# A change to a kernel

A Trainium2 kernel in raw Bass. Each change is traced through the code before it is run; then its result is given, and at the end why.

## The inputs

From the reference program:

~~~python
D_MODEL = 1024
BATCH = 1
SEQ = 1024
DEPTH = 1
CHUNK = 64
Q_BLOCK = 128
SB_HEAD_DIM = 64
SB_WIDTH = D_MODEL // 2
SB_HEADS = SB_WIDTH // SB_HEAD_DIM
GLA_HEADS = 4
GLA_K_WIDTH = D_MODEL // 4
GLA_V_WIDTH = D_MODEL // 2
GLA_KEY_DIM = GLA_K_WIDTH // GLA_HEADS
GLA_VAL_DIM = GLA_V_WIDTH // GLA_HEADS
GLA_RANK = 16
GLA_GATE_TEMP = 16.0
N_BRANCH = 2
EPS = 1e-6
IN_SPLITS = (SB_WIDTH, SB_WIDTH, SB_WIDTH, SB_WIDTH,
             GLA_K_WIDTH, GLA_K_WIDTH, GLA_V_WIDTH, GLA_V_WIDTH,
             GLA_RANK,
             D_MODEL, D_MODEL)
N_IN = 4 * SB_WIDTH + 2 * GLA_K_WIDTH + 2 * GLA_V_WIDTH + GLA_RANK + N_BRANCH * D_MODEL
kernel_name = "stickbreak_gla_gated_hybrid"
_drawn_inputs = setup_inputs
def setup_inputs(seed: int = 0) -> dict:
    key = jax.random.key(seed)
    ks = jax.random.split(key, 12)
    f32 = jnp.float32
    x = jax.random.normal(ks[0], (BATCH, SEQ, D_MODEL), f32)
    g_pre = 1.0 + 0.02 * jax.random.normal(ks[1], (DEPTH, D_MODEL), f32)
    w_in = jax.random.normal(ks[2], (DEPTH, D_MODEL, N_IN), f32) * D_MODEL ** -0.5
    b_gate = 0.01 * jax.random.normal(ks[3], (DEPTH, N_BRANCH * D_MODEL), f32)
    w_alpha_up = jax.random.normal(ks[4], (DEPTH, GLA_RANK, GLA_K_WIDTH), f32) * GLA_RANK ** -0.5
    b_alpha_up = 0.01 * jax.random.normal(ks[5], (DEPTH, GLA_K_WIDTH), f32)
    g_gla_norm = 1.0 + 0.02 * jax.random.normal(ks[6], (DEPTH, GLA_VAL_DIM), f32)
    w_o_sb = jax.random.normal(ks[7], (DEPTH, SB_WIDTH, D_MODEL), f32) * SB_WIDTH ** -0.5
    w_o_gla = jax.random.normal(ks[8], (DEPTH, GLA_V_WIDTH, D_MODEL), f32) * GLA_V_WIDTH ** -0.5
    w_out = jax.random.normal(ks[9], (DEPTH, D_MODEL, D_MODEL), f32) * D_MODEL ** -0.5
    g_final = 1.0 + 0.02 * jax.random.normal(ks[10], (D_MODEL,), f32)
    return {"x": x, "g_pre": g_pre, "w_in": w_in, "b_gate": b_gate,
            "w_alpha_up": w_alpha_up, "b_alpha_up": b_alpha_up, "g_gla_norm": g_gla_norm,
            "w_o_sb": w_o_sb, "w_o_gla": w_o_gla, "w_out": w_out, "g_final": g_final}
def setup_inputs(seed=0):
    import zlib
    import numpy as np
    out = dict(_drawn_inputs(seed))
    spreads = {}
    factors = {'g_pre': 3.721,
     'b_gate': 28.864,
     'b_alpha_up': 24.25,
     'g_gla_norm': 23.582,
     'g_final': 8.487}
    for name, (base, spread) in spreads.items():
        noise = np.random.default_rng([zlib.crc32(name.encode()), seed]).standard_normal(out[name].shape)
        drawn = base * np.exp(spread * noise) if base else spread * noise
        out[name] = __import__('jax').numpy.asarray(drawn.astype(out[name].dtype))
    for name, factor in factors.items():
        out[name] = (out[name] * factor).astype(out[name].dtype)
    return out
~~~

## The kernel

This version passes the check below. Parts that the changes do not touch are left out, as marked.

~~~python
from contextlib import ExitStack
import concourse.bass as bass
from concourse import mybir
ALU = mybir.AluOpType
ACT = mybir.ActivationFunctionType
F32 = mybir.dt.float32
F32R = mybir.dt.float32r
I32 = mybir.dt.int32
P = 128
HALF = 512
EPS = 1e-6
D = 1024
SEQ = 1024
SBW = D // 2
HD = 64
GKW = D // 4
GVW = D // 2
DV = 128
CH = 64
RANK = 16
KT = D // P
ST = SEQ // P
PAIRS = SBW // P
NCH = SEQ // CH
COL_Q, COL_K, COL_V, COL_Z = 0, SBW, 2 * SBW, 3 * SBW
COL_GQ = 4 * SBW
COL_GK = COL_GQ + GKW
COL_GV = COL_GK + GKW
COL_GZ = COL_GV + GVW
COL_LR = COL_GZ + GVW
COL_GA = COL_LR + RANK
COL_GB = COL_GA + D
MM_HALF = KT * 3
STEPS = 18
SHARE = [13, 12, 11, 11, 11, 11, 11, 12] + [8, 8, 8, 9, 9, 10, 12, 16] + [10, 10]
assert sum(SHARE) == 8 * MM_HALF
STACK_STEPS = (9, 14)
SECOND_STEPS = (1, 3)
assert sum(SHARE[:STACK_STEPS[0]]) >= 4 * MM_HALF and sum(SHARE[:STACK_STEPS[1]]) >= 6 * MM_HALF
def plan_projection():
    work = [(j, h, k, p) for j in range(4) for h in range(2) for k in range(KT) for p in range(3)]
    steps, at = [], 0
    for share in SHARE:
        steps.append(work[at:at + share])
        at += share
    return steps
def score_parts(keys):
    parts = 1 if keys <= HALF else 2
    return parts, keys // parts
def plan_rounds():
    rounds = []
    for step in range(STEPS):
        if step in (1, 2):
            rounds.append(("v", step, step - 1))
        if 1 <= step <= 16:
            unit = step - 1
            blocks = unit % 8 + 1
            for b in range(0, blocks, 4):
                rounds.append(("w", step, unit, b, min(4, blocks - b)))
    return rounds
BANKS = {"z0": 38, "v0": 40, "z1": 48, "k1": 50, "v1": 52, "z2": 56, "z3": 58}
BANKS_END = 60
V_UNITS = {"v0": 8, "v1": 4}
TILE_NO = {"z0": 19, "z1": 22, "k1": 23, "z2": 26, "z3": 27}
V_TILES = {"v0": (20, 21), "v1": (24, 25)}
def mix(name, items):
    total = (8 if name[0] == "v" else 2) * MM_HALF
    unit = total // V_UNITS.get(name, 2)
    cuts = sorted(set([at for _, at in items] + list(range(0, total + 1, unit))))
    events = []
    for a, b in zip(cuts, cuts[1:]):
        events += [ev for ev, at in items if at == a]
        events.append(("mm", name, a, b))
        if b % unit == 0:
            events.append(("ev", name, b // unit - 1))
    return events
def gla_events():
    return (
        mix("z0", [(("pre", 20), 0), (("pre", 21), 8), (("pre_lr",), 14)])
# ... lines 80 to 93 stand in the diff
PROD_BANK = (0, 1, 2, 3, 0, 2, 3)
Y_PARTS = {31: ((1, 0), (2, 0)), 32: ((3, 0), (4, 0)), 33: ((5, 0), (6, 0)), 34: ((7, 0), (7, 1)),
           35: ((1, 1), (2, 1)), 36: ((3, 1), (4, 1)), 37: ((5, 1), (6, 1))}
Y_LAST = 37
OP_STEPS = 9
WHOLE_PAIRS = 1
WHOLE_TILES = ((0, 1), (1, 1), (0, 0), (1, 0))
Y_SB_BANKS = 18
Y_BANKS = 32
def turn_numbers():
    numbers, at = {}, 0
    for ev in gla_events():
        if ev[0] in ("lrt", "kt", "out"):
            numbers[ev] = at
            at += 1
        elif ev[0] == "sc":
            numbers[ev] = at
            at += 2
    return numbers
TURN = turn_numbers()
ROUNDS = plan_rounds()
RPP = len(ROUNDS)
R0 = 2 * KT
LAST_ROUND = {r[2]: n for n, r in enumerate(ROUNDS) if r[0] == "w"}
def stickbreak_gla_hybrid(nc, x, g_pre, w_in, b_gate, w_alpha_up, b_alpha_up, g_gla_norm,
                          w_o_sb, w_o_gla, w_out, g_final, out):
    x_rows = x[0].rearrange("(t p) d -> t p d", p=P)
    out_rows = out[0].rearrange("(t p) d -> t p d", p=P)
    w_in_v = w_in[0].rearrange("(k p) c -> p k c", p=P)
    wo_sb_v = w_o_sb[0].rearrange("(k p) c -> p k c", p=P)
    wo_gla_v = w_o_gla[0].rearrange("(k p) c -> p k c", p=P)
    w_out_v = w_out[0].rearrange("(k p) c -> p k c", p=P)
    with ExitStack() as ctx:
        base = (nc.sbuf_base + 63) // 64 * 64
        K = 1024
        def at(name, kb, shape, dt=F32):
            return nc.alloc_sbuf_tensor_at(name, shape, dt, offset=base + int(kb * K))
        w_raw = at("w_raw", 0, [P, 2, KT, P])
        w_hi = at("w_hi", 8, [P, 2, KT, P], F32R)
        w_lo = at("w_lo", 16, [P, 2, KT, P], F32R)
        ident = at("ident", 24, [P, P])
        vec_rows = at("vec_rows", 25, [27, P])
        cols = at("cols", 25.5, [P, 27])
        scratch = at("scratch", 25.6875, [P, 1])
        stats = at("stats", 25.75, [P, 64])
        w_up = at("w_up", 27, [P, GKW])
        h_hi = at("h_hi", 28, [P, KT, SEQ], F32R)
        h_lo = at("h_lo", 60, [P, KT, SEQ], F32R)
        G = at("G", 92, [P, 8, SEQ])
        F = 124
        x_t = at("x_t", F, [P, ST, D])
        junk = at("junk", F + 32, [P, D])
        lr_raw = at("lr_raw", F + 80.5, [P, KT, RANK])
        lr_nat = at("lr_nat", F + 81, [P, ST, 2 * RANK])
        ramp = at("ramp", F + 38, [P, 3, P])
        w2_raw = at("w2_raw", 92, [P, KT, P])
        w2_hi = at("w2_hi", 96, [P, KT, P], F32R)
        w2_lo = at("w2_lo", 100, [P, KT, P], F32R)
        lr_p = at("lr_p", 26, [P, 256])
        wt_hi = [at("wt_hi0", 108, [P, 6, 256], F32R), at("wt_hi1", F + 8, [P, 8, 256], F32R)]
        wt_lo = [at("wt_lo0", 114, [P, 6, 256], F32R), at("wt_lo1", F + 16, [P, 8, 256], F32R)]
        stage_q = at("stage_q", F, [P, SEQ])
        stage_k = at("stage_k", F + 4, [P, SEQ])
        q_st = [at(f"q_st{e}", F + 24 + 4 * e, [P, SEQ], F32R) for e in range(2)]
        k_hi = [at(f"k_hi{e}", F + 32 + 4 * e, [P, SEQ], F32R) for e in range(2)]
        k_lo = [at(f"k_lo{e}", F + 40 + 4 * e, [P, SEQ], F32R) for e in range(2)]
        v_t = at("v_t", F + 48, [P, SEQ])
        v_st = at("v_st", F + 52, [P, 2, ST, P], F32R)
        surv = at("surv", F + 60, [P, 2, SEQ + 8])
        beta = at("beta", F + 68.125, [P, 2, SEQ])
        z_silu = at("z_silu", F + 76.25, [P, SEQ])
        diag = at("diag", 120, [P, SEQ])
        z_sig = at("z_sig", F + 80.25, [P, HALF])
        o_low = [at("o_low0", F + 82.25, [P, 256]), at("o_low1", 24.5, [P, 256])]
        reset = at("reset", F + 8, [P, SEQ])
        t12 = at("t12", F + 12, [P, 2, SEQ])
        t3 = at("t3", F + 20, [P, SEQ])
        q_dec = at("q_dec", F + 24, [P, SEQ])
        k_inv = at("k_inv", F + 28, [P, SEQ])
        k_end = at("k_end", F + 32, [P, ST, P])
        v_nat = at("v_nat", F + 36, [P, ST, 2 * DV])
        v_alt = at("v_alt", F + 4, [P, ST // 2, 2 * DV])
        state = at("state", F + 52, [P, NCH, DV])
        sT = at("sT", F + 68, [P, 2, ST, P])
# ... lines 178 to 180 left out
        vn_hi = at("vn_hi", 108, [P, KT, 2 * DV + 2 * RANK], F32R)
        vn_lo = [at("vn_lo0", 117, [P, KT // 2, 2 * DV], F32R), at("vn_lo1", F + 44, [P, KT // 2, 2 * DV], F32R)]
# ... lines 183 to 185 left out
        gate = at("gate", F + 72, [P, 2, SEQ])
# ... lines 187 to 228 left out
        def bank(name, n=1):
# ... lines 230 to 232 left out
        sc = bank("sc", 2)
        ob = [bank("ob0"), bank("ob1")]
        tr4 = [tr[0], tr[1], ob[0], ob[1]]
        first7 = [tr[0], tr[1], ob[0], ob[1], sc[:, 0:HALF], sc[:, HALF:2 * HALF], pj[1]]
        def v_rows(hp, b):
            if hp == 0:
                return v_nat[:, b, :]
            return v_alt[:, b, :] if b < ST // 2 else v_nat[:, b - ST // 2, :]
# ... lines 241 to 244 left out
        ring4 = [sc[:, 0:HALF], sc[:, HALF:2 * HALF], ob[0][:, :], ob[1][:, :]]
# ... lines 246 to 288 left out
        scored = sem("scored")
        oi_ready = sem("oi_ready")
        oi_sq = sem("oi_sq")
# ... lines 292 to 518 left out
        def _(pool):
# ... lines 520 to 541 left out
            pool.memset(sT[:, :, :, :], 0.0).then_inc(const_done, 1)
# ... lines 543 to 553 left out
        def _(pe):
# ... lines 555 to 613 left out
            def pair(i):
                plan = plan_projection()
                for step in range(STEPS):
                    if step < 16:
# ... lines 618 to 625 left out
                        for c in range(parts):
                            own, dst = slice(width * c, width * c + width), sc[:, HALF * c:HALF * c + width]
# ... lines 628 to 683 left out
            def value_product(name, m):
                t, k, p = m // MM_HALF, m % MM_HALF // 3, m % 3
                per = ST // V_UNITS[name]
                c = BANKS[name] + t // per
                if m == 0:
                    pe.wait_ge(lo_done, V_TILES[name][1] + 1)
                    pe.wait_ge(lr_split, 2)
                if m % (per * MM_HALF) == 0:
                    pe.wait_ge(proj_free, c - 1)
                width = 2 * DV + (2 * RANK if name == "v0" and p != 1 else 0)
                c0 = 256 * (t % per)
                moving = vn_lo[k // 4][:, k % 4, :] if p == 1 else vn_hi[:, k, 0:width]
                mm = pe.matmul(pj[c % 2][:, c0:c0 + width], (h_lo if p == 2 else h_hi)[:, k, P * t:P * t + P], moving,
                               start=(k == 0 and p == 0), stop=(k == KT - 1 and p == 2), skip_group_check=True)
                if m % (per * MM_HALF) == per * MM_HALF - 1:
                    mm.then_inc(proj_ready, 1)
            for ev in gla_events():
                kind = ev[0]
                if kind == "mm":
                    name = ev[1]
                    for m in range(ev[2], ev[3]):
                        if name[0] == "v":
                            value_product(name, m)
                        else:
                            h = m // MM_HALF
                            projection(TILE_NO[name], TILE_NO[name] % 2, BANKS[name] + h, h,
                                       (h, m % MM_HALF // 3, m % 3))
                elif kind == "lrt":
                    n = R3 + TURN[ev]
                    pe.wait_ge(proj_free, BANKS["v0"] + V_UNITS["v0"])
                    pe.wait_ge(tr_free, n - 1)
                    for g in range(2):
                        mm = pe.transpose(tr[n % 2][:, P * g:P * g + P],
                                          lr_nat[:, 4 * g:4 * g + 4, :].rearrange("p j r -> p (j r)"), ident[:, :])
                    mm.then_inc(tr_ready, 1)
                elif kind == "alpha":
                    hp = ev[1]
                    if hp == 0:
                        pe.wait_ge(up_loaded, 128)
                        pe.wait_ge(o_free, 2 + 8 * PAIRS)
                        pe.wait_ge(tr_free, R3 + TURN["lrt",] + 1)
                    else:
                        pe.wait_ge(oi_free, 4)
                    for j in range(4):
                        own = slice(2 * RANK * j, 2 * RANK * j + 2 * RANK)
                        pe.matmul(ring4[j][:, 0:256], w_up[own, P * hp:P * hp + P], lr_p[own, :],
                                  start=True, stop=True).then_inc(alpha_ready, 1)
                elif kind == "kt":
                    hp, r = ev[1:]
                    pe.wait_ge(dve_step, 7 * hp + 7)
                    turn(R3 + TURN[ev], t3[:, :], 4 * r)
                elif kind == "sc":
                    n = R3 + TURN[ev]
                    pe.wait_ge(tr_free, n)
                    for b in range(ST):
                        for e in range(2):
                            for cc in range(2):
                                s0 = P * b + CH * cc
                                mm = pe.matmul(tr[(n + e) % 2][CH * cc:CH * cc + CH, CH * b:CH * b + CH],
                                               k_inv[HD * e:HD * e + HD, s0:s0 + CH],
                                               q_dec[HD * e:HD * e + HD, s0:s0 + CH], start=True, stop=True,
                                               skip_group_check=True)
                            if b == ST - 1:
                                mm.then_inc(tr_ready, 1)
                elif kind == "kv":
                    hp = ev[1]
                    pe.wait_ge(alpha_free, 4 * hp + 4)
                    pe.wait_ge(tr_free, R3 + TURN["kt", hp, 1] + 1)
                    name = "v1" if hp else "v0"
                    pe.wait_ge(proj_free, BANKS[name] + V_UNITS[name])
                    for c in range(NCH - 1):
                        row, b = CH * (c % 2), c // 2
                        kvs = ring4[c % 2 + 2 * (b // 4)][:, P * (b % 4):P * (b % 4) + P]
                        for e in range(2):
                            mm = pe.matmul(kvs[HD * e:HD * e + HD, :], k_end[row:row + CH, b, HD * e:HD * e + HD],
                                           v_rows(hp, b)[row:row + CH, DV * e:DV * e + DV], start=True, stop=True,
                                           skip_group_check=True)
                        if c in (7, NCH - 2):
                            mm.then_inc(kv_ready, 1)
                elif kind == "o":
# ... lines 764 to 784 stand in the diff
                                                       q_dec[own, CH * c:CH * c + CH], state[own, c, :],
                                                       start=False, stop=(j == 3), skip_group_check=True)
                                    if j == 3 and h == 1:
                                        mm.then_inc(oi_ready, 1)
                elif kind == "gm":
                    for m in range(ev[1], ev[2]):
                        g, m = m // (2 * MM_HALF), m % (2 * MM_HALF)
                        if m == 0:
                            pe.wait_ge(lo_done, N4 + g + 1)
                        if g == 0 and m % MM_HALF == 0:
                            pe.wait_ge(proj_free, BANKS_END - 1 + m // MM_HALF)
                        gate_product((N4 + g) % 2, 2 * g, m)
                elif kind == "out":
                    hp, r = ev[1:]
                    pe.wait_ge(oi_free, 4 * hp + 4)
                    turn(R3 + TURN[ev], o_nat[hp][:, r // 2, :, :].rearrange("p b q -> p (b q)"), 4 * (r % 2))
            pe.wait_ge(oi_free, 8)
            def y_products(c, slot, side, br, h):
                for k in range(4):
                    for p in range(3):
                        mm = pe.matmul(ring4[c % 4], (w_lo if p == 2 else w_hi)[:, slot, 4 * side + k, :],
                                       (g_lo if p == 1 else g_hi)[:, G_SLOT[4 * br + k], HALF * h:HALF * h + HALF],
                                       start=(k == 0 and p == 0), stop=(k == 3 and p == 2))
                mm.then_inc(y_ready, 1)
            pe.wait_ge(lo_done, 31)
            for h in range(2):
                for br in range(2):
                    pe.wait_ge(gs_lo, 4 * br + 4)
                    y_products(2 * h + br, 0, br, br, h)
            for n, parts in Y_PARTS.items():
                pe.wait_ge(lo_done, n + 1)
                for side in range(2):
                    for h in range(2):
                        c = 4 * (n - 30) + 2 * side + h
                        if c < 8:
                            pe.wait_ge(y0_free, c - 3)
                        else:
                            pe.wait_ge(y_copied, c - 7)
                        y_products(c, n % 2, side, parts[side][1], h)
            b11 = (h_hi[:, 0:4, 0:HALF], h_lo[:, 0:4, 0:HALF])
            b21 = (h_hi[:, 4:8, 0:HALF], h_lo[:, 4:8, 0:HALF])
            b22 = (h_hi[:, 4:8, HALF:SEQ], h_lo[:, 4:8, HALF:SEQ])
            t1_op = (h_hi[:, 0:4, HALF:SEQ], h_lo[:, 0:4, HALF:SEQ])
            moving = [b11, (t2_op[0][:, :, :], t2_op[1][:, :, :]), t1_op, (t3_op[0][:, :, :], t3_op[1][:, :, :]), b21,
                      b22, (t4_op[0][:, :, :], t4_op[1][:, :, :])]
            T_LO = {1: 12, 2: 12, 3: 12, 6: 16}
            def gate_block(v, j):
                bank_of = gate_banks[v % 2][PROD_BANK[j]]
                if v == 0 and j in T_LO:
                    pe.wait_ge(t_lo, T_LO[j])
                if v == 0 and j == 0:
                    pe.wait_ge(gate_free, 6)
                if v == 0 and j in (2, 3):
                    pe.wait_ge(tr_free, R_END)
                if v == 1 and j < 4:
                    pe.wait_ge(y_copied, Y_BANKS - 4)
                if v >= 2 and j == 0:
                    pe.wait_ge(sig_a, 2 * (v - 2) + 1)
                if v >= 2 and j in (1, 2, 3):
                    pe.wait_ge(comb, 5 * (v - 2) + (1, 4, 5)[j - 1])
                if j == 4:
                    pe.wait_ge(p1_copied, v + 1)
                if j in (5, 6):
                    pe.wait_ge(comb, 5 * v + j - 3)
                pe.wait_ge(item_lo, NP * v + j + 1)
                for k in range(4):
                    for p in range(3):
                        mm = pe.matmul(bank_of, (gw_lo if p == 2 else gw_hi)[j][:, k, :], moving[j][p == 1][:, k, :],
                                       start=(j < 4 and k == 0 and p == 0), stop=(k == 3 and p == 2),
                                       skip_group_check=True)
                mm.then_inc(prod_done, 1)
            for v in range(NP):
                for j in range(NP):
                    gate_block(v, j)
            for c, (t, e) in enumerate(WHOLE_TILES):
                part = 1 - e
                if c == 0:
                    pe.wait_ge(comb, 5 * (NP - 1))
                    pe.wait_ge(sig_a, 2 * (NP - 1))
                if c >= 4:
# ... lines 865 to 886 left out
            def out_block(p, o):
# ... lines 888 to 899 left out
                for j in range(4):
                    for q in range(3):
                        mm = pe.matmul(bank_of, (om_lo if q == 2 else om_hi)[o][:, 3 - j, :],
                                       out_moving[o][q == 1][:, j, :], start=(o < 4 and j == 0 and q == 0),
                                       stop=(j == 3 and q == 2), skip_group_check=True)
# ... lines 905 to 910 left out
            def last_out_block(o, own=slice(0, HALF), spare=0):
# ... lines 912 to 917 left out
                for j in range(4):
                    for q in range(3):
                        mm = pe.matmul(bank_of[:, own], (om_lo if q == 2 else om_hi)[o][:, 3 - j, :],
                                       out_moving[o][q == 1][:, j, own],
                                       start=(o not in (4, 5) and j == 0 and q == 0), stop=(j == 3 and q == 2),
                                       skip_group_check=True)
# ... lines 924 to 929 left out
        def _(act):
# ... lines 931 to 996 left out
            def pair(i, last):
# ... lines 998 to 1000 left out
                for step in range(STEPS):
                    if step < 16:
# ... lines 1003 to 1005 left out
                        scores = sc[:, :].rearrange("p (c w) -> p c w", c=2)[:, 0:parts, 0:width]
# ... lines 1007 to 1048 left out
                            g = unit % 8 // 2
                            act.wait_ge(tr_ready, RPP * i + R0 + n + 1)
                            act.activation(wt_hi[g % 2][:, b0:b0 + nb, P * (unit % 2):P * (unit % 2) + P],
                                           tr[n % 2][:, 0:P * nb].rearrange("p (b q) -> p b q", q=P),
                                           ACT.Copy).then_inc(tr_act, 1)
            with act.Fori(0, PAIRS - 1) as i:
                pair(i, False)
            pair(PAIRS - 1, True)
            act.wait_ge(o_free, 2 + 8 * PAIRS)
            act.wait_ge(g_done, 8 * PAIRS)
            def gz_sigmoid(c, h):
                act.wait_ge(proj_ready, c + 1)
                act.wait_ge(proj_free, c)
                act.activation(gz_sig[:, :], pj[h][:, :], ACT.Sigmoid).then_inc(proj_act, 1)
            SLOT_DONE = {20: 38, 21: 38, 22: 38, 23: 40, 24: 48, 25: 48, 26: 50, 27: 52, 28: 58}
            def prefetch(n):
                if n in (20, 21, 24, 25):
                    act.wait_ge(raw_loaded[n % 2], 16 * loads_of(n))
                    act.wait_ge(proj_ready, SLOT_DONE[n])
                    act.activation(vn_hi[:, :, P * (n % 2):P * (n % 2) + P], w_raw[:, n % 2, :, :], ACT.Copy)\
                        .then_inc(hi_done, 1)
                else:
                    high_part(n, n % 2, loads_of(n), proj_ready, SLOT_DONE[n])
            def body_evacuate(name, u):
                c = BANKS[name] + u
                if name[0] == "z":
                    gz_sigmoid(c, u)
                elif name == "v0":
                    act.wait_ge(proj_ready, c + 1)
                    act.activation(v_nat[:, u, :], pj[c % 2][:, 0:2 * DV], ACT.Copy).then_inc(proj_act, 1)
                elif name == "v1":
                    stage(v_rows(1, 2 * u), c, 0, c % 2)
                else:
                    act.wait_ge(dve_step, 3)
                    stage(stage_q, c, u, u)
            def copy_round(n, dst):
                act.wait_ge(tr_ready, n + 1)
                act.activation(dst, tr[n % 2][:, 0:256].rearrange("p (b d) -> p b d", d=P), ACT.Copy)\
                    .then_inc(tr_act, 1)
            def split_g(k):
                act.activation(g_hi[:, G_SLOT[k], :], G[:, k, :], ACT.Copy).then_inc(gs_hi, 1)
            def gate_half(g, h):
                act.wait_ge(gate_ready, 2 * g + h + 1)
                act.activation(gate[:, g, HALF * h:HALF * h + HALF], pj[h][:, :], ACT.Sigmoid,
                               bias=cols[:, 8 + 8 * g:9 + 8 * g]).then_inc(gate_free, 1)
            def y_high(n, done_sem, done):
                act.wait_ge(half_loaded[n % 2], 16 * ((n - 28) // 2))
                high_part(n, n % 2, loads_of(n), done_sem, done)
            t1, t2 = t12[:, 0, :], t12[:, 1, :]
            for ev in gla_events():
                kind = ev[0]
                if kind == "pre":
                    prefetch(ev[1])
                elif kind == "pre_lr":
                    act.wait_ge(lr_loaded, 16)
                    act.activation(vn_hi[:, :, 2 * DV:2 * DV + RANK], lr_raw[:, :, :], ACT.Copy).then_inc(lr_split, 1)
                elif kind == "ev":
                    body_evacuate(ev[1], ev[2])
                elif kind == "alpha":
                    hp = ev[1]
                    for j in range(4):
                        act.wait_ge(alpha_ready, 4 * hp + j + 1)
                        act.activation(t1.rearrange("p (g j s) -> p j g s", g=2, j=4)[:, j, :, :],
                                       ring4[j][:, 0:256].rearrange("p (g s) -> p g s", g=2), ACT.Abs,
                                       bias=cols[:, 24 + hp:25 + hp]).then_inc(alpha_abs, 1)
                elif kind == "log1":
                    s0 = 5 * ev[1]
                    act.wait_ge(alpha_abs, 4 * ev[1] + 4)
                    act.activation(t1, t1, ACT.Exp, scale=-1.0).then_inc(act_step, 1)
                    act.wait_ge(act_step, s0 + 1)
                    act.activation(t1, t1, ACT.Ln, bias=1.0).then_inc(act_step, 1)
                elif kind == "log2":
                    act.wait_ge(dve_step, 7 * ev[1] + 2)
                    act.activation(t2, t1, ACT.Exp, scale=1.0 / 16).then_inc(act_step, 1)
                    act.activation(t3[:, :], t1, ACT.Exp, scale=-1.0 / 16).then_inc(act_step, 1)
                elif kind == "decay":
                    act.wait_ge(dve_step, 7 * ev[1] + 6)
                    act.activation(t2, t2, ACT.Exp, scale=1.0 / 16).then_inc(act_step, 1)
                elif kind == "kt":
                    copy_round(R3 + TURN[ev], k_end[:, 4 * ev[2]:4 * ev[2] + 2, :])
                elif kind == "oi":
                    for r in range(4):
                        n = 4 * ev[1] + r
                        act.wait_ge(oi_ready, n + 1)
                        if r >= 2:
                            act.wait_ge(oi_sum, n - 1)
                        act.activation(t3[:, HALF * (r % 2):HALF * (r % 2) + HALF], ring4[r], ACT.Square)\
                            .then_inc(oi_sq, 1)
                elif kind == "norm":
                    act.wait_ge(oi_sum, 4 * ev[1] + 4)
                    act.activation(stats[:, 32:48], stats[:, 16:32], ACT.Sqrt, bias=stats[:, 63:64],
                                   scale=1.0 / DV).then_inc(sq_done, 1)
                elif kind == "gate":
                    high_part(N4 + 1, (N4 + 1) % 2, loads_of(N4 + 1), proj_ready, BANKS_END)
                elif kind == "gev":
                    gate_half(0, ev[1])
                elif kind == "gs":
                    split_g(ev[1])
                elif kind == "y30":
                    y_high(30, gate_ready, 2)
            act.wait_ge(tr_free, R_END)
            for k in range(5, 8):
                split_g(k)
            a11, a12 = graw[:, 0, 0:4, :], graw[:, 0, 4:8, :]
            a21, a22 = graw[:, 1, 0:4, :], graw[:, 1, 4:8, :]
            item_src = [a11, s2t[:, :, :], a21, s3t[:, :, :], a12, s4t[:, :, :], a22]
            def wout_high(c):
                e, kk = c // 4, 2 * (c % 4)
                act.wait_ge(wout_loaded[c], 16)
                act.wait_ge(prod_done, NP * (NP - 1) + (4 if e else 2))
                act.activation(wout_hi[e][:, kk:kk + 2, :], wout_raw[c][:, :, :], ACT.Copy).then_inc(wout_h, 1)
            def split_m0(part):
                ks = slice(1, KT) if part == 0 else slice(0, 1)
                act.wait_ge(m_ready, 2)
                act.wait_ge(m_step, 3 * NP if part else 3 * (NP - 1))
                act.wait_ge(prod_done, NP * (NP - 1) + 2)
                act.activation(m_hi[0][:, ks, :], mT[:, ks, 0:P], ACT.Copy).then_inc(mt_hi, 1)
            gate_half(1, 0)
            gate_half(1, 1)
            y_high(31, gate_ready, 4)
            def copy_y(n, b):
                c = 4 * (n - 31) + b
                act.wait_ge(y_ready, c + 5)
                if c == 0:
                    act.wait_ge(m_ready, 2)
                if c >= 2:
                    act.wait_ge(y_stored[c % 2], 16 * (c // 2))
                act.activation(y_ring[:, c % 2, :], ring4[c % 4], ACT.Copy).then_inc(y_copied, 1)
            t1_hi = h_hi[:, 0:4, HALF:SEQ]
            def high_t(q, dst, src):
                act.wait_ge(t_raw, q)
                act.activation(dst, src, ACT.Copy).then_inc(t_hi, 1)
            def high_item(v, j):
                if j in (0, 4, 6):
                    act.wait_ge(graw_loaded, 32 * v + 32)
                else:
                    act.wait_ge(s_ready, 4 * v + (0, 3, 2, 1, 0, 4)[j])
                if v:
                    act.wait_ge(prod_done, NP * (v - 1) + j + 1)
                else:
                    act.wait_ge(y_ready, Y_SB_BANKS if j < 2 else Y_BANKS)
                    if j == 4:
                        act.wait_ge(lo_done, Y_LAST)
                act.activation(gw_hi[j][:, :, :], item_src[j], ACT.Copy).then_inc(item_hi, 1)
            for n in range(31, Y_LAST + 1):
                if n < Y_LAST:
                    y_high(n + 1, y_ready, 4 * (n - 30))
                k = n - 31
                copy_y(n, 0)
                if k < 4:
                    high_t(3 * k + 1, t3_op[0][:, k, :], tt[:, 2, :])
                elif n in (35, 36):
                    high_t(2 * n - 57, t4_op[0][:, 2 * n - 70, :], tt4[:, 0, :])
                copy_y(n, 1)
                if k < 4:
                    high_t(3 * k + 2, t1_hi[:, k, :], tt[:, 1, :])
                    high_t(3 * k + 3, t2_op[0][:, k, :], tt[:, 0, :])
                elif n in (35, 36):
                    high_t(2 * n - 56, t4_op[0][:, 2 * n - 69, :], tt4[:, 2, :])
                copy_y(n, 2)
                if n == Y_LAST:
                    high_item(0, 0)
                    high_item(0, 1)
                copy_y(n, 3)
            def finish_b(v):
                act.wait_ge(comb, 5 * v + 5)
                act.activation(gates2[:, 1, 0:HALF], gates2[:, 1, 0:HALF], ACT.Sigmoid,
# ... lines 1216 to 1369 left out
        def _(dve):
# ... lines 1371 to 1517 left out
            def body_evacuate(name, u):
# ... lines 1519 to 1523 left out
                elif name == "v0":
                    dve.wait_ge(proj_act, c + 1)
                    dve.tensor_copy(lr_nat[:, u, :], pj[c % 2][:, 2 * DV:2 * DV + 2 * RANK]).then_inc(proj_free, 1)
                elif name == "v1":
                    dve.wait_ge(proj_act, c + 1)
                    dve.tensor_copy(v_rows(1, 2 * u + 1), pj[c % 2][:, 256:HALF]).then_inc(proj_free, 1)
# ... lines 1530 to 1540 left out
            for ev in gla_events():
                kind = ev[0]
                if kind == "pre":
# ... lines 1544 to 1546 left out
                elif kind == "pre_lr":
                    dve.wait_ge(lr_split, 1)
                    dve.tensor_tensor(vn_hi[:, :, 2 * DV + RANK:2 * DV + 2 * RANK], lr_raw[:, :, :],
                                      vn_hi[:, :, 2 * DV:2 * DV + RANK].bitcast(F32), ALU.subtract)\
# ... lines 1551 to 1590 left out
                elif kind == "kt":
                    hp, r = ev[1:]
                    copy_round(R3 + TURN[ev], R3 + 2 * hp + r, k_end[:, 4 * r + 2:4 * r + 4, :])
                elif kind == "sc":
                    for e in range(2):
                        n = R3 + TURN[ev] + e
                        dve.wait_ge(tr_ready, n + 1)
                        for cc in range(2):
                            own = slice(CH * cc, CH * cc + CH)
                            ins = dve.copy_predicated(sT[own, e, :, own], mask8[own, :, :].bitcast(I32),
                                                      tr[n % 2][own, :].rearrange("p (b q) -> p b q", q=CH))
                        ins.then_inc(tr_free, 1)
                elif kind == "st":
# ... lines 1604 to 1615 left out
                elif kind == "oi":
# ... lines 1617 to 1622 left out
                elif kind == "norm":
# ... lines 1624 to 1632 left out
                elif kind == "gs":
# ... lines 1634 to 1636 left out
                elif kind == "gate":
                    low_part(N4 + 1, (N4 + 1) % 2)
                elif kind == "out":
                    hp, r = ev[1:]
                    n, e, cc = R3 + TURN[ev], r % 2, r // 2
                    dve.wait_ge(proj_free, BANKS["z3" if hp else "z1"] + 2)
                    dve.wait_ge(tr_ready, n + 1)
                    by_row = [buf.rearrange("p (b c s) -> p c b s", b=ST, c=2)[:, cc, :, :]
# ... lines 1645 to 1654 left out
            for h in range(2):
                hs = slice(HALF * h, HALF * h + HALF)
                for br in range(2):
                    dve.wait_ge(y_ready, 2 * h + br + 1)
                    dve.tensor_tensor(y_g[h][:, br, :], ring4[2 * h + br], gate[:, br, hs], ALU.mult)\
# ... lines 1660 to 1997 left out
~~~

## The check

Each version is built for the chip and then run in the instruction-level simulator with its race detector on. The run must end, and the outputs must be finite and agree with the reference within bounds. A version can fail by a data race, a semaphore race, a deadlock, NaN or inf, wrong values, a read of memory that it has not written, or a refusal by the build. The simulator fills memory that was never written with NaN and refuses most reads of bytes that still belong to an earlier tile.

## Change 1, to the kernel above

~~~diff
--- before.py
+++ after.py
@@ -80,14 +80,14 @@
         + mix("v0", [(("pre", 22), 60), (("pre", 23), 100)])
         + mix("z1", [(("lrt",), 4), (("pre", 24), 5), (("alpha", 0), 8), (("log1", 0), 25)])
         + mix("k1", [(("log2", 0), 2), (("pre", 25), 25), (("decay", 0), 25), (("end", 0), 26)])
-        + mix("v1", [(("kt", 0, 0), 4), (("kt", 0, 1), 12), (("sc", 0), 22), (("kv", 0), 24), (("st", 0, 0, 8), 25),
-                     (("st", 0, 8, 15), 31), (("pre", 26), 60), (("o", 0), 88), (("oi", 0), 92), (("norm", 0), 97), (("pre", 27), 98),
+        + mix("v1", [(("kt", 0, 0), 4), (("kt", 0, 1), 12), (("sc", 0), 24), (("kv", 0), 24), (("st", 0, 0, 8), 25),
+                     (("st", 0, 8, 15), 31), (("pre", 26), 60), (("o", 0), 88), (("oi", 0), 88), (("norm", 0), 97), (("pre", 27), 98),
                      (("alpha", 1), 168)])
         + mix("z2", [(("out", 0, 0), 1), (("out", 0, 1), 4), (("out", 0, 2), 8), (("out", 0, 3), 12), (("log1", 1), 13),
                      (("log2", 1), 25)])
         + mix("z3", [(("pre", 28), 0), (("decay", 1), 1), (("end", 1), 2), (("kt", 1, 0), 26), (("kt", 1, 1), 31),
-                     (("sc", 1), 36), (("kv", 1), 40), (("st", 1, 0, 8), 41), (("st", 1, 8, 15), 42)])
-        + [("gate",), ("gm", 0, 22), ("o", 1), ("gm", 22, 24), ("oi", 1), ("gs", 0), ("gev", 0), ("gs", 1), ("gm", 24, 48),
+                     (("sc", 1), 40), (("kv", 1), 40), (("st", 1, 0, 8), 41), (("st", 1, 8, 15), 42)])
+        + [("gate",), ("gm", 0, 22), ("o", 1), ("oi", 1), ("gm", 22, 24), ("gs", 0), ("gev", 0), ("gs", 1), ("gm", 24, 48),
            ("norm", 1), ("y30",), ("gs", 2), ("gev", 1), ("gm", 48, 68), ("out", 1, 0), ("gm", 68, 72), ("out", 1, 1),
            ("gs", 3), ("gm", 72, 76), ("out", 1, 2), ("gm", 76, 80), ("out", 1, 3), ("gs", 4), ("gm", 80, 96)])
 NP = 7
@@ -764,21 +764,25 @@
                     hp = ev[1]
                     pe.wait_ge(tr_free, R3 + TURN["sc", hp] + 2)
                     pe.wait_ge(state_done, (NCH - 1) * (hp + 1))
-                    for e in range(2):
+                    for own_rows in (False, True):
                         for j in range(4):
                             for h in range(2):
                                 for cc in range(2):
+                                    e = cc if own_rows else 1 - cc
                                     b, rows = 2 * j + h, slice(CH * cc, CH * cc + CH)
                                     mm = pe.matmul(ring4[2 * cc + e][CH * h:CH * h + CH, P * j:P * j + P],
-                                              sT[rows, e, b, rows], v_rows(hp, b)[rows, DV * e:DV * e + DV],
-                                              start=(j == 0), stop=False, skip_group_check=True)
-                    mm.then_inc(scored, 1)
+                                                   sT[rows, e, b, rows], v_rows(hp, b)[rows, DV * e:DV * e + DV],
+                                                   start=(j == 0), stop=False, skip_group_check=True)
+                        if not own_rows:
+                            mm.then_inc(scored, 1)
                 elif kind == "oi":
-                    pe.wait_ge(scored, ev[1] + 1)
-                    for j in range(4):
-                        for cc in range(2):
+                    for own_rows in (True, False):
+                        if not own_rows:
+                            pe.wait_ge(scored, ev[1] + 1)
+                        for j in range(4):
                             for h in range(2):
-                                for e in range(2):
+                                for cc in range(2):
+                                    e = cc if own_rows else 1 - cc
                                     c, own = 2 * (2 * j + h) + cc, slice(HD * e, HD * e + HD)
                                     if c:
                                         mm = pe.matmul(ring4[2 * cc + e][CH * h:CH * h + CH, P * j:P * j + P],
~~~

### Trace

**Step 1: the hunks in order.**
- Event list, `v1`: `("sc", 0)` moves from product 22 to 24, and `("oi", 0)` from 92 to 88.
- Event list, `z3`: `("sc", 1)` moves from 36 to 40. In the tail, `("oi", 1)` moves ahead of `("gm", 22, 24)`.
- `o` on PE: the loop `for e in range(2)` becomes `for own_rows in (False, True)` with `e = cc if own_rows else 1 - cc`. It touches the `ring4` banks, `sT` and `v_rows`. `scored` is now incremented after the first pass only.
- `oi` on PE: the outer loop is `own_rows in (True, False)`, then j, h, cc. The `scored` wait sits before the second pass. It touches the `ring4` banks, `q_dec`, `state` and `oi_ready`.

**Step 2: event order.** Does a moved event change its order relative to an event it exchanges with? `mix` emits `[ev for ev, at in items if at == a]` in list order. At 24 that gives `sc`, then `kv`. At 88 it gives `o`, then `oi`. For `v1` the unit is 192 // 4 = 48, so the evacuations still fall at 48, 96, 144 and 192. In `z3`, `sc` and `kv` both sit at 40, in that order. `turn_numbers` counts `lrt`, `kt`, `sc` and `out`, whose mutual order is unchanged, so `TURN` keeps its values. PE, ACT and DVE walk the same list. `oi` crosses only products: 88 to 92 of `v1`, and `("gm", 22, 24)` in the tail. These products go to `pj`, and no printed line ties `oi` to them. The moves themselves create no cycle in the printed waits.

**Step 3: banks and row tiles in `o`.** The output bank is `ring4[2 * cc + e]`, and the stationary and moving rows start at 64·cc, so the row tile is cc. On the first pass, cc=0 gives e=1 and bank 1, while cc=1 gives e=0 and bank 2. On the second pass, cc=0 gives bank 0 and cc=1 gives bank 3. Could different row tiles share a bank here? Each bank receives only one cc, so they cannot.

**Step 4: start flags in `o`.** `start=(j == 0)` occurs once for each bank and each h. The output partitions 64h to 64h+63 are two whole quadrants. The Trainium skill's PSUM page says that a first matmul clears the bits of the bank on the quadrants it writes. For j=0, h=1, the clear leaves the quadrants of h=0 alone. For j=1, 2 and 3, columns 128j start with clear bits and are overwritten, then set. The `oi` products with `start=False` then add onto the same columns. All 32 (j, h, cc, e) combinations remain covered exactly once. The sums are unchanged.

**Step 5: row tiles between `o` and `oi`.** `oi` contracts over `own = slice(HD * e, HD * e + HD)`, so its row tile is e. For bank 0 (cc=0, e=0), `o` and `oi` both use row tile 0; for bank 3 both use row tile 1. Bank 1 is written by `o` from row tile 0 and by `oi` from row tile 1, and bank 2 the other way round. The PSUM page warns that two row tiles writing one bank and quadrant collide. Does the earlier increment cover banks 1 and 2? It is attached to pass one, j=3, h=1, cc=1, the last write to these banks in `o`. Matmuls complete in program order, so `scored >= hp + 1` covers all sixteen products of that pass. `pe.wait_ge(scored, ev[1] + 1)` stands before the pass of `oi` that writes banks 1 and 2. Banks 0 and 3 need no wait between row tiles. This part is sound.

**Step 6: the increments of `oi_ready`.** The kept lines are `if j == 3 and h == 1: mm.then_inc(oi_ready, 1)`, inside the innermost loop. Which bank does each increment announce?

Before the change, the order was j, cc, h, e. At j=3:
- cc=0, h=1, e=0: bank 0, count 1.
- cc=0, h=1, e=1: bank 1, count 2.
- cc=1, h=1, e=0: bank 2, count 3.
- cc=1, h=1, e=1: bank 3, count 4.

After the change, for hp=0:
- pass True, j=3, h=1, cc=0, e=0: bank 0, count 1.
- pass True, j=3, h=1, cc=1, e=1: bank 3, count 2.
- then `wait_ge(scored, 1)` and the whole second pass begins. It starts at j=0, h=0, cc=0, where c=0 is skipped, then cc=1 with c=1 writes bank 2, then h=1, cc=0 with c=2 writes bank 1.
- pass False, j=3, h=1, cc=0, e=1: bank 1, count 3.
- cc=1, e=0: bank 2, count 4.

The announcement order is now banks 0, 3, 1, 2.

**Step 7: the consumer.** ACT's `oi` is unchanged:
`n = 4 * ev[1] + r`, `act.wait_ge(oi_ready, n + 1)`, then `act.activation(t3[...], ring4[r], ACT.Square)`.
- r=0: count 1, reads bank 0, which is complete.
- r=1: count 2, reads bank 1. At count 2 only banks 0 and 3 are complete. The seven or eight products per bank of the second pass are still to be issued or in flight. Bank 1's last write carries count 3.
- r=2: count 3 and `oi_sum >= n - 1`, reads bank 2. Its last write carries count 4.
- r=3: count 4, bank 3, complete.

Does another wait order the r=1 read after bank 1's writes? For r=1 the `r >= 2` wait does not apply. The engine's remaining path is its own queue behind r=0, whose only new condition is count 1. Nothing printed makes ACT await count 3. In the other direction, PE's second pass waits only on `scored`, a semaphore PE itself raises, so PE does not wait for ACT either. The PE writes to bank 1 and the ACT read of the same bank, on all its quadrants, have no order. For hp=1 the same holds with counts 5 to 8: r=1 waits 6, while bank 1 is announced by 7.

**Step 8: what the race would bring.** If ACT comes early, it squares partial sums (scores without the state term), or touches the bank in the same cycle as the PE write. The first is wrong statistics and the second a bank collision. Either is behind the missing order, which the race detector sees directly. The DVE side of `oi` is left out (lines 1617 to 1622), but it cannot order ACT's r=1 read.

**Step 9: remaining places.** `q_dec` and `state` reads in the first pass of `oi` follow the `state_done` wait in `o` on the same queue. `kt` reads of `t3` keep their place before `oi`. Moving `sc` later leaves `wait_ge(tr_free, n)` with the same value. No new operand has an illegal start: rows are at 0 or 64 and output partitions at 0 or 64.

**Step 10: weighing.** The reordered products are numerically sound, and the `scored` split protects the row tiles. The fault is that `oi_ready` counts now announce banks 0, 3, 1, 2 while ACT reads 0, 1, 2, 3. It exists on every schedule as an absent ordering, and is first met at `oi`, hp=0, r=1. No deadlock precedes it, since the total stays at four increments per `oi`. The forecast is a data race on PSUM bank `ring4[1]` between PE and ACT.

Verdict before the run: it fails with a data race (chance of passing: 3 in 100).

### Result

The version failed with a data race.

~~~text
PsumBankConflict: PSUM bank conflict (core 0): Activation READ(sc) and the earlier PE WRITE(sc) both use PSUM bank 5, partitions 0-31, and nothing orders them: the earlier instruction is PE instruction #2403 and engine Activation is only synchronized with PE instructions through #2391.
Prior Instruction I-2640 :  PE Matmult out=[dt.float32@sc_set+896:[[1024, 64], [1, 128]]] in=[dt.float32@state_99_set+132608:[[2048, 64], [1, 128]], dt.float32@q_dec_94_set+66304:[[1024, 64], [1, 64]]] start_tensor_calc=False stop_tensor_calc=True tile_size=(64, 64) tile_position=(64, 0) 
Current Instruction I-5365 : ACT Activation wait:S[oi_ready]>=2 out=[dt.float32@t3_93_set+512:[[1024, 128], [1, 512]]] in=[dt.float32@sc_set+512:[[1024, 128], [1, 512]], 0, 1, 0] func=ActivationFunctionType.Square  update:S[oi_sq]++1
~~~

## Trying a fix

Step 7 found this. The message's ACT Square waits `oi_ready` >= 2 and reads sc+512, which is `ring4[1]`. PE is ordered through #2391, the end of the first pass; write #2403, twelve products later, is j=3, h=0, cc=0, e=1 at sc+896. ACT's thresholds must follow the announcement order 0, 3, 1, 2.

~~~diff
--- before.py
+++ after.py
@@ -1134,5 +1134,5 @@
                     for r in range(4):
                         n = 4 * ev[1] + r
-                        act.wait_ge(oi_ready, n + 1)
+                        act.wait_ge(oi_ready, 4 * ev[1] + (1, 3, 4, 4)[r])
                         if r >= 2:
                             act.wait_ge(oi_sum, n - 1)
~~~

Bank 1 is finished at count 3 and bank 2 at count 4, so ACT now waits for each bank's last write, for both values of hp. PE's second pass waits only on `scored`, so no cycle arises, and the total stays at four. The remaining risk is DVE's left-out `oi` code: it likely follows `oi_sq`, but a direct `oi_ready` wait with the old counts would race too. Chance of passing: 88 in 100.

The patched version passed the check.

The pass agrees that the counts 1, 3, 4, 4 are enough for both values of hp, though the patched version was not run on a chip. The patch cures the fault and keeps the change's product order. It gives up nothing needed: r=3 waits for 4 where 2 would do, but it already queues behind r=2's wait for 4. The forecast's remark on DVE was a guess at left-out lines; the pass shows no race there.

## Why change 1 failed

A count on a semaphore that several banks share stands for a bank only through the order in which the producer increments it. Before the change the `oi` loops ran j, cc, h, e, so the increments fell on banks 0, 1, 2, 3, and the wait for `n + 1` protected each read.

The deciding rule, guarding PSUM by bank, is from the Trainium skill's PSUM page. The fault would also matter on a chip: a read early enough squares partial sums, and a read that collides with PE's write raises an error and mostly returns wrong data.

The trace in hindsight. The decisive work is step 6, which lists the new increment order, and step 7, which sets it against the unchanged reader at r=1. The result settles the bank, the reader and the count of 2. Step 7 also names r=2: count 3 against `ring4[2]`, whose last write carries count 4. The message does not report that pair, which was not run alone, and the 4 in the patched version removes it. The acceptance in steps 3 to 5 of the start flags, and of the `scored` split for the row tiles, agrees with the pass of the patched version, though a pass in the simulator is no proof for the chip. Step 8's remark on the DVE side of `oi` touches left-out lines; the race on r=1 does not depend on them.

To carry over. When a loop nest that signals several PSUM banks through one counting semaphore is reordered, list which bank each increment now completes and compare it with the count that every reader waits for.
